# A change to a kernel

A Trainium2 kernel in raw Bass. Each change is traced through the code before it is run; then its result is given, and at the end why.

## The inputs

From the reference program:

~~~python
D_MODEL = 1024
BATCH = 1
SEQ = 512
DEPTH = 2
DEC_BATCH = 8
DEC_SEQ = 1
PAST_LEN = 256
PAGE_SIZE = 128
HEAD_DIM = 64
N_HEADS_A = D_MODEL // HEAD_DIM
N_HEADS_B = D_MODEL // HEAD_DIM
N_KV_B = N_HEADS_B // 4
DILATED = ((128, 1), (512, 4), (2048, 16))
N_DIL = len(DILATED)
BLOCK = 128
ROT_DIM = HEAD_DIM // 4
ROPE_THETA = 500000.0
N_GROUPS = 4
EXPERTS_PER_GROUP = 8
N_EXPERTS = N_GROUPS * EXPERTS_PER_GROUP
TOP_K = 2
D_EXPERT = D_MODEL // 4
N_A_LAYERS = DEPTH // 2
N_B_LAYERS = DEPTH - N_A_LAYERS
SB_BIAS_MIN = 2.0
SB_BIAS_MAX = 8.0
RMS_EPS = 1e-6
NEG_INF = -1e30
kernel_name = "yoco_stickbreak_dilated_hmoe_step"
~~~

The reference program's inputs, by name, type and shape:

~~~text
x_prompt: float32 [1, 512, 1024]
x_sample: float32 [8, 1, 1024]
cache_kv_a: float32 [1, 20, 128, 2, 16, 64]
cache_kv_b1: float32 [8, 128, 2, 4, 64]
cache_kv_b2: float32 [8, 256, 2, 4, 64]
cache_kv_b3: float32 [8, 256, 2, 4, 64]
page_table: int32 [8, 2]
g_attn: float32 [2, 1024]
g_ffn: float32 [2, 1024]
w_qkv_a: float32 [1, 1024, 3072]
w_o_a: float32 [1, 1024, 1024]
sb_bias: float32 [1, 16]
g_kv: float32 [1024]
w_kv_b: float32 [1024, 1536]
k_norm_b: float32 [3, 64]
w_q_b: float32 [1, 1024, 3072]
q_norm_b: float32 [1, 3, 64]
w_o_b: float32 [1, 1024, 1024]
w_router_group: float32 [2, 1024, 4]
b_router_group: float32 [2, 4]
w_router_expert: float32 [2, 1024, 32]
b_router_expert: float32 [2, 32]
w_gate: float32 [2, 32, 1024, 256]
w_up: float32 [2, 32, 1024, 256]
w_down: float32 [2, 32, 256, 1024]
~~~

## The kernel

This version passes the check below. Parts that the changes do not touch are left out, as marked.

~~~python
import math
from contextlib import ExitStack, contextmanager
import numpy as np
import concourse.bass as bass
from concourse import mybir
F32 = mybir.dt.float32
I32 = mybir.dt.int32
ALU = mybir.AluOpType
ACT = mybir.ActivationFunctionType
AX_X = mybir.AxisListType.X
ds = bass.ds
D = 1024
SEQ, DEC = 512, 8
TOK = SEQ + DEC
HALF = TOK // 2
TILES = [(t, 128) for t in range(SEQ // 128)] + [(SEQ // 128, DEC)]
NT = len(TILES)
KT = D // 128
HD = 64
NH = D // HD
NPAIR = NH // 2
# ... lines 22 to 27 left out
NDIL = 3
# ... lines 29 to 31 left out
CAP = 64
# ... lines 33 to 36 left out
CONST = {}
# ... lines 38 to 46 left out
def constants():
    c = np.zeros((128, NCONST), np.float32)
    def put(name, a):
        lo, hi = CONST[name]
# ... lines 51 to 91 left out
class Steps:
    def __init__(self, sem):
        self.sem, self.total, self.n, self.base = sem, 0, 0, 0
# ... lines 95 to 102 left out
    def done(self):
# ... lines 104 to 109 left out
def flat(ap):
    return ap.rearrange("p a b -> p (a b)")
def lay_out(given):
# ... lines 113 to 120 left out
    weights = np.concatenate([given.pop("w_router_group"), given.pop("w_router_expert")], axis=-1)
# ... lines 122 to 124 left out
def build(nc, a, outs):
# ... lines 126 to 134 left out
    with ExitStack() as ctx:
        def sb(name, shape, dt=F32, to=ctx):
            return to.enter_context(nc.sbuf_tensor(name, shape, dt))
        live, ended = [[]], []
        def sem(name):
            live[-1].append(nc.alloc_semaphore(name=name))
            return live[-1][-1]
# ... lines 142 to 147 left out
        def clear_ended():
            while ended:
                nc.clear_and_free_semaphores(ended.pop())
        ps = ctx.enter_context(nc.psum_tensor("ps", [128, 8 * 512], F32))
        def bank(b, n=1):
            return ps[:, 512 * b:512 * (b + n)]
# ... lines 154 to 158 left out
        ident, ones = C("ident"), C("ones")
# ... lines 160 to 173 left out
        def router_of_layer(layer):
            s_r.append(sem(f"router_in{layer}"))
            s_wr.append(sem(f"router_scaled{layer}"))
            s_ahead.append(sem(f"x_turned_ahead{layer}"))
# ... lines 178 to 193 left out
        class Norm:
# ... lines 195 to 201 left out
            def load(self, sp):
                for row, g in zip(self.gb, self.gains):
                    sp.dma_start(row[:, :], g.partition_broadcast(128)).then_inc(self.s_g, 16)
# ... lines 205 to 220 left out
        class OutProjection:
# ... lines 222 to 226 left out
            def load(self, sp, turn, pairs):
                for m in pairs:
                    sp.dma_start(self.w[m], self.w_o[128 * m:128 * m + 128, :]).then_inc(self.s_in[turn], 16)
# ... lines 230 to 240 left out
            def add(self, dve, turn, i, at=6):
# ... lines 242 to 244 left out
                nc.vector.tensor_tensor(xh, xh, bank(at + n)[0:TILES[t][1], :], ALU.add).then_inc(self.s_added, 1)
            def added(self, t):
                return self.total + 2 if t == NT - 1 else self.total - 2 * (NT - 1) + 2 * t + 2
        PIECE = 2 * D
        slots = sb("slots", [128, 12 * PIECE])
        apart = sb("apart", [128, 2, PIECE])
        RING = 20
        NHOME = 12
        APART = (18, 19)
        HOME = (0, 1, 2, 3, 4, 7, 8, 5, 6, 18, 19, 9, 10, 11, 12, 13, 14, 15, 17, 16)
        SIGNALS = 8
# ... lines 256 to 266 left out
        def weights_of_layer(layer):
            s_gin.append([nc.alloc_semaphore(name=f"gate_up_in{s}_{layer}") for s in range(SIGNALS)])
            s_din.append([nc.alloc_semaphore(name=f"down_in{s}_{layer}") for s in range(SIGNALS)])
# ... lines 270 to 278 left out
        UW = HD + KQ
        WB = ARENA + KT * TOK
# ... lines 281 to 286 left out
        def unit_pieces(g):
            lo, hi = WB + g * KT * UW, WB + (g + 1) * KT * UW
# ... lines 289 to 292 left out
        def rows_of_layer(layer):
            s_back.append([nc.alloc_semaphore(name=f"y_back{t}_{layer}") for t in range(NT)])
# ... lines 295 to 306 left out
        xnT = sb("xnT_a", [128, KT, TOK], to=phA)
        EARLY_B = (ARENA + KT * TOK) // PIECE
# ... lines 309 to 312 left out
        wA = sb("wA", [128, 3, KT, 128], to=phA)
        s_w = [sem(f"w_{n}_in") for n in "qkv"]
# ... lines 315 to 318 left out
        wq_all = work[:, 0:KT * D].rearrange("p (n k c) -> p n k c", n=NPAIR, k=KT)
        gain_a = sb("gain_a", [128, KT], to=phA)
        last_norm[0] = norm
        wo_hi = sb("wo_hi", [128, NPAIR // 2, D], to=phA)
        out_a = OutProjection("a", a["w_o_a"][0], [flat(xnT)[:, D * m:D * m + D] for m in range(NPAIR // 2)]
                              + [wo_hi[:, m, :] for m in range(NPAIR // 2)], ((4, 5, 6), (0, 1, 2, 3, 7)))
        OFF = {0: 0, 1: 512, 3: 896, 2: 1024}
        QOFF = {0: 0, 2: 128, 3: 512, 1: 1024}
        DIAGONALS = ((0, 384), (896, 256))
# ... lines 328 to 333 stand in the diff
            nbias = sb("nbias", [128, NH], to=ph)
            sr = work[:, 0:4 * NZ].rearrange("p (x h n) -> p x h n", x=2, h=2)
            beta, rest = sr[:, 0], sr[:, 1]
            w = work[:, 4 * NZ:6 * NZ].rearrange("p (h n) -> p h n", h=2)
            keep = gain_row
            oh_a = wA[:, 1:3].rearrange("p q k n -> p q (k n)")
            osum, junk = oh_a[:, 0, :], flat(qkvT)[:, 0:D]
# ... lines 341 to 345 left out
            spare = wA[:, 0].rearrange("p k n -> p (k n)")
# ... lines 347 to 351 left out
            first_sems = [s_ident, s_xn, s_tp, s_ev, s_tables, s_wq]
            for first in first_sems:
                live[-1].remove(first)
            xn, idle, junk0 = vres[:, 12:14, :], vres[:, 14, 0:640], vres[:, 15, :]
            def rows_of_x(t):
# ... lines 357 to 362 stand in the diff
            s_av, s_oev, s_kvt, s_kve, s_kvo = (sem("av_done"), sem("av_copied"), sem("kv_turned"),
                                                sem("kv_tok_ready"), sem("kv_stored"))
            s_vres = sem("past_v_in")
            s_k = [sem(f"past_k_in{i}") for i in range(3)]
            s_qp, s_qr, s_qst = (sem(n) for n in ("sq_done",
# ... lines 368 to 370 left out
                sem(n) for n in ("sz_done", "sprod_done", "sz_ready", "sexp_ready", "slog_ready", "ssoftplus", "stails", "slogw",
                                 "sweights", "spv_done", "so_ready"))
# ... lines 373 to 378 stand in the diff
                lo, hi = (3 * n, 3 * n + 1) if part == 0 else (3 * n + 1, 3 * n + 3)
                return [u for u in range(lo, hi) if u < len(units)]
            @block.sync
            def _(sp):
                def load_x(t):
                    sp.dma_start(x[0:TILES[t][1], t, :], rows_of_x(t)).then_inc(s_x[t], 16)
                def load_qkv(m, n):
                    sp.dma_start(wA[:, m], a["qkv_pairs_a"][n, m]).then_inc(s_w[m], 16)
# ... lines 387 to 405 left out
                for n in range(NPAIR):
                    for m in range(3):
                        if m == 2 and n in queries:
                            if n == 0:
                                sp.wait_ge(s_qr, 1)
                                sp.dma_start(qa_rows, qrow).then_inc(s_qst, 16)
                                sp.wait_ge(s_qst, 16)
# ... lines 413 to 426 stand in the diff
                    for c in range(2):
                        dst_p = a_prompt[0, 0].rearrange("(t p) c h e -> p t c (h e)", p=128)
                        sp.dma_start(dst_p[:, :, c, 128 * n:128 * n + 128], kv_tok[:, c, 0:4, :]).then_inc(s_kvo, 16)
                        dst_s = a_sample[0, :, 0].rearrange("b c h e -> b c (h e)")
                        sp.dma_start(dst_s[:, c, 128 * n:128 * n + 128], kv_tok[0:DEC, c, 4, :]).then_inc(s_kvo, 16)
                sp.wait_ge(s_scan, 4 * NPAIR)
                norm.load(sp)
                sp.wait_ge(s_zero, 1)
                for r in range(0, 2 * TOK, 128):
                    n = min(128, 2 * TOK - r)
                    sp.dma_start(y_rows[r:r + n, :], gain_row2[0:n, :]).then_inc(s_cleared, 16)
                sp.wait_ge(s_pv, 2)
                sp.wait_ge(s_av, NPAIR)
# ... lines 440 to 442 left out
                sp.wait_ge(s_kvo, 64 * NPAIR)
            @block.tensor
            def _(pe):
                def turn_in(t):
                    rows = TILES[t][1]
                    pe.wait_ge(s_xn, t + 2)
                    if t >= 2:
                        pe.wait_ge(s_ev, t - 1)
# ... lines 451 to 481 stand in the diff
                    nc.tensor.matmul(bank(4), idle[:, 0:128], idle[:, 128:640], start=True, stop=True)
                pe.wait_ge(s_ident, 32)
                for t in range(2):
                    turn_in(t)
                project(0, 0)
                project(1, 0)
                turn_kv(0, 0)
                pe.wait_ge(s_wq, 16)
                for k in range(KT):
                    for q in range(4):
                        last = nc.tensor.matmul(bank(0)[32 * q:32 * q + DEC, 0:256].rearrange("p (n c) -> p n c", n=2), xnT[:, k, SEQ:TOK],
                                                wq_all[:, 2 * q:2 * q + 2, k, :], start=(k == 0), stop=(k == KT - 1))
                last.then_inc(s_qp, 1)
                project(2, 0)
                turn_kv(1, 0)
                def turn_weights(n, h):
                    pe.wait_ge(s_a, 2 * n + h + 1)
                    for c in (0, 1, 3, 2):
                        for b in range(c, 4):
                            o = 1536 * h + OFF[c] + 128 * (b - c)
                            last = nc.tensor.transpose(ps[:, o:o + 128], beta[:, h, QOFF[b] + 128 * c:QOFF[b] + 128 * c + 128], ident)
                    last.then_inc(s_at, 1)
                for n in range(NPAIR):
# ... lines 505 to 510 stand in the diff
                            r = slice(64 * h, 64 * h + 64)
                            o = 1536 * h + QOFF[b]
                            last = nc.tensor.matmul(ps[:, o:o + 128 * b + 128], qkvT[r, 0, 128 * b:128 * b + 128],
                                                    qkvT[r, 1, 0:128 * b + 128], start=True, stop=True)
# ... lines 515 to 528 stand in the diff
                            out_a.product(pe, 0, i)
                        turn_weights(n, 0)
                        out_a.product(pe, 0, 5)
                        out_a.product(pe, 0, 6)
                        turn_weights(n, 1)
                        out_a.product(pe, 0, 7)
                        pe.wait_ge(s_so, 1)
                        pe.wait_ge(out_a.s_added, 8)
                        tails = bank(7)
                        nc.tensor.matmul(tails[:, 0:128], C("tri"), sps[:, 0:128], start=True, stop=False, skip_group_check=True)
                        nc.tensor.matmul(tails[:, 0:128], ones, sps[:, 128:256], start=False, stop=True, skip_group_check=True)
                        nc.tensor.matmul(tails[:, 128:256], C("tri"), sps[:, 128:256], start=True, stop=True,
                                         skip_group_check=True).then_inc(s_ct, 1)
                    pe.wait_ge(s_aev, 2 * n + 2)
                    for c in range(4):
                        for x2 in range(2):
                            lo, hi = max(128 * c, 256 * x2), 256 * x2 + 256
# ... lines 546 to 567 left out
                pe.wait_ge(s_oev, 2 * NPAIR)
# ... lines 569 to 579 left out
                out_a.product(pe, 1, 3)
                pe.wait_ge(s_fin, 1)
                for m in range(NPAIR):
                    for q in range(4):
                        last = nc.tensor.matmul(bank(0)[32 * q:32 * q + DEC, 0:256], oT[:, m, SEQ:TOK],
                                                out_a.w[m][:, 256 * q:256 * q + 256], start=(m == 0), stop=(m == NPAIR - 1))
                last.then_inc(s_op, 1)
                out_a.product(pe, 1, 4)
                out_a.product(pe, 1, 5)
                out_a.product(pe, 1, 6)
                out_a.product(pe, 1, 7)
                pe.wait_ge(s_od, 2)
                pe.wait_ge(s_oa, 2)
                for t in range(2):
                    pe.wait_ge(out_a.s_added, out_a.added(t))
                    turn_tile(t).then_inc(s_ahead[0], 1)
            @block.scalar
# ... lines 597 to 603 stand in the diff
                for t in range(NT):
                    act.wait_ge(s_x[t], 16)
                    first_norm.square(act, t, junk0)
                for m in range(3):
                    for h in range(2):
# ... lines 609 to 614 stand in the diff
                        z = ps[:, 1536 * h:1536 * h + NZ]
# ... lines 616 to 625 stand in the diff
                        nc.scalar.activation(ws[:, :], ws[:, :], ACT.Ln, bias=1.0).then_inc(s_lg, 1)
                    act.wait_ge(s_at, 2 * n + 1)
                    nc.scalar.activation(w[:, 0, :], ps[:, 0:NZ], ACT.Copy).then_inc(s_aev, 1)
                    if n < LAST:
                        for h in range(2):
                            proj_copy(2, n + 1, h)
# ... lines 632 to 635 left out
                for q in range(2):
                    act.wait_ge(s_pv, q + 1)
                    nc.scalar.activation(oh_a[:, q, 512:D], bank(3 * q + 1), ACT.Copy).then_inc(s_oha, 1)
                def square(t):
                    act.wait_ge(out_a.s_added, out_a.added(t))
# ... lines 641 to 643 left out
                for q in range(2, 4):
                    nc.scalar.activation(osum[0:DEC, 256 * q:256 * q + 256], bank(0)[32 * q:32 * q + DEC, 0:256], ACT.Copy).then_inc(s_oa, 1)
# ... lines 646 to 649 left out
            def _(dve):
# ... lines 651 to 680 left out
                nc.vector.tensor_scalar(nbias[:, :], bias[:, :], -1.0, None, ALU.mult).then_inc(s_nb, 1)
                dve_do(nc.vector.memset(keep[:, :], 0.0))
                for n, at in enumerate((0, 384, 896)):
                    ins = nc.vector.tensor_scalar(keep[:, at:at + 128], C("below"), -1.0, 1.0, ALU.mult, ALU.add)
                dve_do(ins)
                def kv_copy(n, c):
                    if n:
                        dve.wait_ge(s_kvo, 64 * n)
                    dve.wait_ge(s_kvt, 2 * n + c + 1)
                    nc.vector.tensor_copy(flat(kv_tok[:, c, 0:4, :]), bank(6)).then_inc(s_kve, 1)
                    nc.vector.tensor_copy(kv_tok[0:DEC, c, 4, :], bank(7)[0:DEC, 0:128]).then_inc(s_kve, 1)
                def past_scores(u):
                    b, c = units[u]
                    dve.wait_ge(s_k[u % 3], 16 * (u // 3 + 1))
                    dve.wait_ge(s_qin[b % QSLOTS], 16 * (b // QSLOTS + 1))
                    if u:
                        dve.wait_ge(s_z, u)
# ... lines 698 to 703 stand in the diff
                    ins = nc.vector.tensor_copy(qrow[:, 256 * q:256 * q + 256], bank(0)[32 * q:32 * q + DEC, 0:256])
                ins.then_inc(s_qr, 1)
                kv_copy(0, 1)
                for n in range(NPAIR):
                    if n == LAST:
# ... lines 709 to 716 left out
                                                       op1=ALU.min).then_inc(s_zz, 1)
                    for u in units_in(n, 0):
                        past_scores(u)
# ... lines 720 to 739 stand in the diff
                                                       op1=ALU.add).then_inc(s_so, 1)
                        out_a.add(dve, 0, 7)
                    dve.wait_ge(s_at, 2 * n + 2)
                    nc.vector.tensor_copy(w[:, 1, :], ps[:, 1536:1536 + NZ]).then_inc(s_aev, 1)
                    if n == LAST:
                        dve.wait_ge(s_ct, 1)
                        nc.vector.tensor_tensor(ws[:, :], zw, bank(7)[:, 0:256], ALU.subtract).then_inc(s_lw, 1)
                    for u in units_in(n, 1):
                        past_scores(u)
                    if n == LAST - 1:
# ... lines 750 to 753 left out
                    for x2 in range(2):
                        nc.vector.tensor_copy(oT[:, n, 256 * x2:256 * x2 + 256],
                                              ps[:, 1280 + 1536 * x2:1536 + 1536 * x2]).then_inc(s_oev, 1)
# ... lines 757 to 764 left out
                nc.vector.tensor_copy(oT[:, :, SEQ:TOK], bank(2)[:, 0:DEC * NPAIR].rearrange("p (n b) -> p n b", b=DEC)).then_inc(s_fin, 1)
# ... lines 766 to 772 left out
                for n, ready, count in ((0, s_od, 2), (1, s_oa, 2)):
                    dve.wait_ge(ready, count)
                    xh = x[0:DEC, NT - 1, 512 * n:512 * n + 512]
                    nc.vector.tensor_tensor(xh, xh, osum[0:DEC, 512 * n:512 * n + 512], ALU.add).then_inc(out_a.s_added, 1)
                dve_do.done()
            @block.gpsimd
            def _(pool):
# ... lines 780 to 790 left out
                                            ).then_inc(signal, 16)
                def next_keys(some):
                    for u in some:
# ... lines 794 to 802 stand in the diff
                        pool.wait_ge(s_sg, 4 * n + 2 * h + 2)
                        for lo, step in DIAGONALS:
# ... lines 805 to 810 stand in the diff
                            past(u, 1)
                    if n == LAST - 2:
                        pool.wait_ge(s_e, len(units))
                        for u in range(6):
                            past(u, 1)
# ... lines 816 to 822 stand in the diff
        def open_ring(sp, sems):
            for s in sems:
                sp.nop().then_inc(s, 1)
        @scoped
        def moe(layer, norm):
            L = str(layer)
# ... lines 829 to 831 left out
            early = (NHOME, EARLY_B)[layer]
            s_gate_up_in, s_down_in = s_gin[layer], s_din[layer]
            with ExitStack() as ph, nc.Block() as block:
                oT_flat = flat(oT)
                xnT = [oT_flat[:, D * w:D * w + D].rearrange("p (k m) -> p k m", k=KT) for w in range(2)]
# ... lines 837 to 848 left out
                def table(half, rows, *shape):
                    lo = taken[half]
# ... lines 851 to 855 left out
                LAST = NE // 2 - 1
# ... lines 857 to 869 left out
                at = table(0, 128, 2 * NT, CAP)
# ... lines 871 to 887 left out
                kept = sb("kept" + L, [128, 2, 2, NT], to=ph)
# ... lines 889 to 979 left out
                def _(sp):
# ... lines 981 to 991 left out
                    if layer == 0:
                        sp.wait_ge(s_cleared, 16 * (-(-2 * TOK // 128)))
# ... lines 994 to 1036 left out
                def _(pe):
# ... lines 1038 to 1078 left out
                    tables(bank(7), at, [lambda rows, c, q=q: who[0:rows, c, q].rearrange("p s i -> p (s i)") for q in range(2)],
                           NE, halves=2).then_inc(s_tab, 1)
# ... lines 1081 to 1120 left out
                    def over_tables():
# ... lines 1122 to 1124 left out
                        tables(bank(7), at, [lambda rows, c: owho[0:rows, c].rearrange("p s i -> p (s i)")], 2 * NOVER).then_inc(s_tab, 1)
# ... lines 1126 to 1140 left out
                def _(act):
                    for t, rows in TILES:
# ... lines 1143 to 1148 left out
                        nc.scalar.activation(xnT[t % 2][:, :, 0:rows], src[:, :, 0:rows], ACT.Copy).then_inc(s_ev, 1)
# ... lines 1150 to 1184 left out
                    nc.scalar.activation(sel_turned[:, 0:SEQ], bank(2), ACT.Copy).then_inc(s_selt, 1)
                    nc.scalar.activation(sel_turned[:, SEQ:TOK], bank(3)[:, 0:DEC], ACT.Copy).then_inc(s_selt, 1)
                    experts(NE // 2 - 1, ROUNDS - 1, 1, last_pair=True)
                    with further_blocks(act) as (m, _):
                        act.wait_ge(s_xt, m + NE + 1)
                        nc.scalar.activation(over_xT[:, :, 0:CAP], bank(2).rearrange("p (k c) -> p k c", k=KT),
                                             ACT.Copy).then_inc(s_xe[0], 1)
# ... lines 1192 to 1197 left out
                def _(dve):
# ... lines 1199 to 1240 left out
                    V.tensor_tensor(g4[:, 2], lg[:, :, 0:NG], st[:, 0, :].unsqueeze(2).to_broadcast([128, NT, NG]),
                                    ALU.subtract).then_inc(s_ex, 1)
                    V.tensor_tensor(st[:, 6, :], st[:, 4, :], st[:, 2, :], ALU.subtract).then_inc(s_ex, 1)
# ... lines 1244 to 1327 left out
                    def experts(v, b, stored=None):
# ... lines 1329 to 1336 left out
                        for q in range(2):
                            dve.wait_ge(s_dn[q], v + 1)
                            copy_y_right(y_last if v is LAST else ysb[b], q).then_inc(s_ye[q], 1)
# ... lines 1340 to 1364 left out
                def _(pool):
# ... lines 1366 to 1368 left out
                    def gather(v):
                        if v >= 2:
                            pool.wait_ge(s_xt, 2 * (v - 1))
                        pool.indirect_dma_start(out=xs[v % 2][:, :], out_offset=None, in_=xn_rows, in_offset=rows_of(idx, 0, v),
                                                bounds_check=TOK - 1, oob_is_err=False).then_inc(s_xs[v % 2], 16)
                    def scatter(v):
                        for q in range(2):
                            pool.wait_ge(s_ye[q], 2 * v + 3)
                        pool.indirect_dma_start(out=y_rows, out_offset=rows_of(idx, 1, v), in_=ysb[v % 2][:, :], in_offset=None,
                                                bounds_check=2 * TOK - 1, oob_is_err=False).then_inc(s_yo[v % 2], 16)
# ... lines 1379 to 1387 left out
                    pool.wait_ge(s_cleared, 16 * (-(-2 * TOK // 128)))
# ... lines 1389 to 1405 left out
                    with further_blocks(pool, over_rows_free, count) as (m, _):
# ... lines 1407 to 1410 left out
                        pool.indirect_dma_start(out=xs[0][0:CAP, :], out_offset=None, in_=xn_rows,
                                                in_offset=bass.IndirectOffsetOnAxis(ap=oidx[:, 0:1], axis=0),
                                                bounds_check=TOK - 1, oob_is_err=False).then_inc(s_xs[0], 16)
# ... lines 1414 to 1416 left out
                        pool.indirect_dma_start(out=y_rows, out_offset=bass.IndirectOffsetOnAxis(ap=oidx[:, 1:2], axis=0),
                                                in_=ysb[0][0:CAP, :], in_offset=None,
                                                bounds_check=2 * TOK - 1, oob_is_err=False).then_inc(o_yo, 16)
# ... lines 1420 to 1425 left out
            with ExitStack() as ph, nc.Block() as block:
# ... lines 1427 to 1464 left out
                def _(act):
                    for k in range(2):
                        nc.scalar.activation(weigh[:, k, :], ident[0:DEC, 0:DEC], ACT.Copy, scale=wts[0:DEC, k, FEW:FEW + 1]).then_inc(s_act, 1)
                    for t in SHARED:
                        act.wait_ge(s_back[layer][t], 32)
                        nc.scalar.activation(far(t), far(t), ACT.Copy, scale=wts[:, 1, t:t + 1]).then_inc(s_act, 1)
                    act.wait_ge(s_sum, NT)
                    for q in range(4):
                        nc.scalar.activation(x[0:DEC, FEW, 256 * q:256 * q + 256], bank(0)[32 * q:32 * q + DEC, 0:256], ACT.Copy).then_inc(s_act, 1)
# ... lines 1474 to 1509 left out
        def layer_b(norm, next_norm):
# ... lines 1511 to 1523 left out
            with ExitStack() as ph, nc.Block() as block:
# ... lines 1525 to 1556 left out
                s_kvo = [sem(f"b_kv_stored{g}") for g in range(NDIL)]
                s_cb, s_xt, s_xc, s_gn, s_gain, s_rso, s_rsi, s_ws, s_proj, s_ev, s_rope, s_kk = (
# ... lines 1559 to 1575 left out
                def _(sp):
                    def next_weights(j, g):
                        sp.wait_ge(s_proj, NCHUNK * (3 * (j - 1) + g) + NT)
                        load_unit(sp, j, g)
                    def store_kv(j, g):
                        sp.wait_ge(s_rope, 3 * j + g + 1)
                        out_p, out_s, rows = kv_out[g]
                        for which, src in ((1, vo[:, j % 2, g]), (0, tok[:, g, 0:4, HD:2 * HD])):
                            dst = out_p[0, :, which, j, :]
                            if g:
                                sp.dma_start(dst.rearrange("(i r) e -> i r e", r=4), src).then_inc(s_kvo[g], 16)
                            else:
                                sp.dma_start(dst, src[:, 3, :]).then_inc(s_kvo[g], 16)
                        for which, c in ((1, 0), (0, HD)):
                            sp.dma_start(out_s[:, 0, which, j, :], tok[0:DEC, g, 4, c:c + HD]).then_inc(s_kvo[g], 16)
                        sp.dma_start(q_rows[g, :, j, :], tok[0:DEC, g, 4, 2 * HD:]).then_inc(s_kvo[g], 16)
# ... lines 1592 to 1625 left out
                    for j in range(NKV):
# ... lines 1627 to 1631 left out
                        else:
                            sp.wait_ge(s_proj, NCHUNK * NDIL * NKV)
# ... lines 1634 to 1639 left out
                        for g in range(2):
                            if j < NKV - 2:
                                next_weights(j + 2, g)
                            elif j == NKV - 2:
                                sp.wait_ge(s_proj, NCHUNK * (3 * (NKV - 1) + g) + NT)
# ... lines 1645 to 1649 left out
                def _(pe):
# ... lines 1651 to 1656 left out
                    def project(j, g, c, between=None):
                        n = 3 * j + g
                        i = NCHUNK * n + c
                        if c == 0:
                            pe.wait_ge(s_ws, 2 * n + 2)
                        if i >= 2:
                            pe.wait_ge(s_ev, i - 1)
                        if c < 4:
                            cols = slice(128 * c, 128 * c + 128) if g == 0 else slice(c, SEQ, 4)
                            if n == 0:
                                pe.wait_ge(s_xc, c + 1)
                            for kt in range(KT):
                                if kt == KT // 2 and between:
                                    between()
                                last = nc.tensor.matmul(bank(i % 2)[:, 0:UW], xT[:, kt, cols], wB[:, g, kt, :],
                                                        start=(kt == 0), stop=(kt == KT - 1))
                        else:
                            if n == 0:
                                pe.wait_ge(s_xc, NT)
                            for kt in range(KT):
                                for q in range(4):
                                    last = nc.tensor.matmul(bank(i % 2)[32 * q:32 * q + DEC, 0:UQ], xT[:, kt, SEQ:TOK],
                                                            wB[:, g, kt, UQ * q:UQ * q + UQ], start=(kt == 0), stop=(kt == KT - 1))
                        last.then_inc(s_proj, 1)
# ... lines 1681 to 1738 left out
                    def weigh(j, i):
# ... lines 1740 to 1745 left out
                        for n, (g, b, lo, o) in enumerate(blocks):
                            cols = slice(b, SEQ, 4) if g else slice(128 * b, 128 * b + 128)
                            v = vo[:, j % 2, g, b if g or lo else b - 1, :]
                            for h in range(2):
                                last = nc.tensor.matmul(bank(2)[64 * h:64 * h + 64, cols], v, pT[:, q % 2, 512 * h + 128 * o:512 * h + 128 * o + 128],
                                                        start=(s == 0 and n == 0), stop=(s == 3 and n == len(blocks) - 1),
                                                        skip_group_check=True)
# ... lines 1753 to 1853 left out
                def _(act):
# ... lines 1855 to 1883 left out
                    def p_copy(j, i):
# ... lines 1885 to 1888 left out
                        lo = 128 if i % 4 == 2 else 0
# ... lines 1890 to 1899 left out
                def _(dve):
# ... lines 1901 to 1980 left out
                    def p_copy(j, i):
# ... lines 1982 to 1985 left out
                        lo = 128 if i % 4 == 2 else 0
# ... lines 1987 to 2144 left out
            with ExitStack() as ph, nc.Block() as block:
# ... lines 2146 to 2178 left out
                def _(pe):
# ... lines 2180 to 2208 left out
                    for q in range(2):
                        for g, lo, hi in ((0, 0, 128),) + tuple((g, 128 + lo, 128 + hi) for g, lo, hi in ranges):
                            for m in range(2):
                                for i in range(4):
                                    last = nc.tensor.matmul(scores_of(q)[32 * i:32 * i + 32, lo:hi], qm[:, m, DEC * g + 4 * q + i, :],
                                                            keysT[:, 4 * q + i, m, lo:hi], start=(m == 0), stop=(m == 1),
                                                            skip_group_check=True)
# ... lines 2216 to 2370 left out
~~~

## The check

Each version is built for the chip and then run in the instruction-level simulator with its race detector on. The run must end, and the outputs must be finite and agree with the reference within bounds. A version can fail by a data race, a semaphore race, a deadlock, NaN or inf, wrong values, a read of memory that it has not written, or a refusal by the build. The simulator fills memory that was never written with NaN and refuses most reads of bytes that still belong to an earlier tile.

## Change 1, to the kernel above

~~~diff
--- before.py
+++ after.py
@@ -328,6 +328,15 @@
         SCANS = ((0, 1024, 0), (1024, 256, 256))
         NZ = 1280
         LAST = NPAIR - 1
+        HK = KT // 2
+        NPROD, NREAD = 7, 5
+        mixed = flat(wo_hi)
+        mix_w = mixed[:, 0:4 * HK * 128].rearrange("p (i k c) -> p i k c", i=4, k=HK)
+        first_p, sum_16, sum_167 = [mixed[:, 4 * HK * 128 + HALF * i:4 * HK * 128 + HALF * (i + 1)] for i in range(3)]
+        mix_x = [flat(apart)[:, HK * HALF * i:HK * HALF * (i + 1)].rearrange("p (k m) -> p k m", k=HK) for i in range(3)]
+        mix_x.append(mixed[:, D * NPAIR // 2 - HK * HALF:].rearrange("p (k m) -> p k m", k=HK))
+        def in_plain(m, n, h):
+            return 2 * m + h + 1 if n == 0 else 6 + 2 * (n - 1) + h + 1
         with ExitStack() as ph, nc.Block() as block:
             qkvT = sb("qkvT", [128, 3, TOK], to=ph)
             kv_tok = sb("kv_tok", [128, 2, NT, 128], to=ph)
@@ -357,6 +366,8 @@
                 return a["x_prompt"][0, 128 * t:128 * t + 128, :] if t < 4 else a["x_sample"][:, 0, :]
             def turned_bank(t):
                 return bank(2 * (t % 2), 2).rearrange("p (k m) -> p k m", k=KT)
+            s_mixx, s_mixw, s_mp, s_ma, s_md = (sem(n) for n in ("tokens_mixed", "weights_mixed", "mixed_products_done",
+                                                                 "mixed_read_act", "mixed_read_dve"))
             s_proj, s_pev, s_qk, s_sg = sem("proj_done"), sem("proj_copied"), sem("scores_done"), sem("sigmoids_ready")
             s_keep, s_nb, s_msk = sem("keep_ready"), sem("bias_negated"), sem("sigmoids_masked")
             s_scan, s_a, s_at, s_aev = sem("rests_scanned"), sem("weights_ready"), sem("weights_turned"), sem("weights_copied")
@@ -373,6 +384,9 @@
             s_ohd, s_oha, s_ot, s_op, s_od, s_oa = (
                 sem(n) for n in ("sheads_copied_dve", "sheads_copied_act", "sheads_turned", "srows_done", "srows_copied_dve",
                                  "srows_copied_act"))
+            early_sems = [s_mixx, s_mixw, s_mp, s_ma, s_md, s_qp, s_qr, s_qst, s_nb]
+            for early in early_sems:
+                live[-1].remove(early)
             s_w0, s_zero, s_tops = sem("sweights_cleared"), sem("zero_row"), sem("tables_read")
             units = [(b, c) for b in range(DEC) for c in range(NCH)]
             def units_in(n, part):
@@ -413,14 +427,19 @@
                             for b in queries[n]:
                                 query(b)
                         if n < LAST:
-                            sp.wait_ge(s_proj, 6 * n + 2 * m + 2)
+                            if n and m < 2:
+                                sp.wait_ge(s_mixw, 4 * n)
+                                sp.wait_ge(s_mp, NPROD * (n - 1) + (3, 6)[m])
+                            else:
+                                sp.wait_ge(s_proj, in_plain(m, n, 1))
                             load_qkv(m, n + 1)
                     if n == LAST:
-                        sp.wait_ge(s_proj, 6 * NPAIR)
-                        out_a.load(sp, 1, range(NPAIR // 2))
-                    if n == 1:
+                        sp.wait_ge(s_mp, NPROD * LAST)
+                        sp.wait_ge(s_md, NREAD * LAST)
                         out_a.load(sp, 0, (4, 5, 6))
                         out_a.load(sp, 1, (7,))
+                        sp.wait_ge(s_proj, in_plain(2, LAST, 1))
+                        out_a.load(sp, 1, range(NPAIR // 2))
                     elif n == 2:
                         load_router(sp, 0)
                     sp.wait_ge(s_kve, 4 * n + 4)
@@ -451,31 +470,62 @@
                     for k in range(KT):
                         last = nc.tensor.transpose(turned_bank(t)[:, k, 0:rows], xn[0:rows, t % 2, k:D:KT], ident[0:rows, 0:rows])
                     last.then_inc(s_tp, 1)
-                def project(m, n):
+                def project(m, n, halves=(0, 1)):
                     pe.wait_ge(s_w[m], 16 * n + 16)
-                    if m == 0 and n:
-                        pe.wait_ge(s_kve, 4 * n)
                     if m == 2:
                         pe.wait_ge(s_kve, 4 * n + 2)
                     half = SEQ // 2 if m == 0 else HALF
-                    for h in range(2):
+                    for h in halves:
+                        if n and h == 1:
+                            pe.wait_ge(s_md, NREAD * n)
                         if m == 0 and n == 0 and h == 1:
                             for t in range(2, NT):
                                 turn_in(t)
                         if n == 0:
                             pe.wait_ge(s_ev, (2, 4)[h] if m == 0 else (3, NT)[h])
                         if m == 1:
-                            pe.wait_ge(s_pev, 6 * n + h + 1)
+                            pe.wait_ge(s_pev, h + 1)
                         for k in range(KT):
                             last = nc.tensor.matmul(bank(6 + h)[:, 0:half], wA[:, m, k, :],
                                                     xnT[:, k, half * h:half * h + half],
                                                     start=(k == 0), stop=(k == KT - 1))
                         last.then_inc(s_proj, 1)
+                def mixed_part(at, weights, tokens, start, stop):
+                    for k in range(HK):
+                        last = nc.tensor.matmul(bank(at)[:, 0:HALF], weights[:, k, :], tokens[:, k, :],
+                                                start=(start and k == 0), stop=(stop and k == HK - 1), skip_group_check=True)
+                    last.then_inc(s_mp, 1)
+                def project_mixed(n):
+                    q, kw = wA[:, 0], wA[:, 1]
+                    x11, x21, x22 = xnT[:, 0:HK, 0:HALF], xnT[:, HK:KT, 0:HALF], xnT[:, HK:KT, HALF:TOK]
+                    a, d = 2 * (n - 1), NREAD * (n - 1)
+                    pe.wait_ge(s_w[0], 16 * n + 16)
+                    pe.wait_ge(s_kve, 4 * n)
+                    mixed_part(7, q[:, 0:HK], x11, True, False)
+                    pe.wait_ge(s_mixw, 4 * n)
+                    pe.wait_ge(s_mixx, 4)
+                    mixed_part(6, mix_w[:, 1], mix_x[1], True, False)
+                    pe.wait_ge(s_ma, a + 1)
+                    mixed_part(7, q[:, HK:KT], x21, False, True)
+                    pe.wait_ge(s_md, d + 1)
+                    mixed_part(6, mix_w[:, 2], mix_x[2], False, False)
+                    pe.wait_ge(s_ma, a + 2)
+                    mixed_part(7, mix_w[:, 0], mix_x[0], True, False)
+                    pe.wait_ge(s_md, d + 2)
+                    pe.wait_ge(s_w[1], 16 * n + 16)
+                    mixed_part(6, kw[:, HK:KT], mix_x[3], False, True)
+                    pe.wait_ge(s_md, d + 3)
+                    mixed_part(7, mix_w[:, 3], x22, False, True)
+                def kv_place(c, n, t):
+                    o = 1536 + NZ if c == 0 and n and t == NT - 1 else 512 * 6 + 128 * t
+                    return ps[0:TILES[t][1], o:o + 128]
                 def turn_kv(c, n):
-                    pe.wait_ge(s_pev, 6 * n + 4 + 2 * c)
+                    if c == 0 and n:
+                        pe.wait_ge(s_md, NREAD * (n - 1) + 4)
+                    else:
+                        pe.wait_ge(s_pev, in_plain(1 + c, n, 1))
                     for t, rows in TILES:
-                        last = nc.tensor.transpose(ps[0:rows, 512 * 6 + 128 * t:512 * 6 + 128 * t + 128],
-                                                   qkvT[:, 1 + c, 128 * t:128 * t + rows], ident)
+                        last = nc.tensor.transpose(kv_place(c, n, t), qkvT[:, 1 + c, 128 * t:128 * t + rows], ident)
                     last.then_inc(s_kvt, 1)
                 pe.wait_ge(s_xn, 1)
                 for _ in range(5):
@@ -505,6 +555,9 @@
                     for b in (3, 2, 0, 1):
                         if n == 0 and b == 3:
                             pe.wait_ge(s_qr, 1)
+                        if b == 3 and n:
+                            pe.wait_ge(s_ma, 2 * n)
+                            pe.wait_ge(s_md, NREAD * n)
                         if b == 1 and n:
                             pe.wait_ge(s_oev, 2 * n)
                         for h in range(2):
@@ -515,14 +568,14 @@
                             if b == 1:
                                 last.then_inc(s_qk, 1)
                     if n < LAST:
-                        project(0, n + 1)
-                        project(1, n + 1)
+                        project_mixed(n + 1)
+                        turn_kv(0, n + 1)
                         turn_weights(n, 0)
-                        turn_kv(0, n + 1)
+                        project(2, n + 1, (0,))
                         turn_weights(n, 1)
-                        project(2, n + 1)
+                        project(2, n + 1, (1,))
                     else:
-                        pe.wait_ge(s_pev, 6 * NPAIR)
+                        pe.wait_ge(s_pev, in_plain(2, LAST, 1))
                         pe.wait_ge(s_kve, 4 * NPAIR)
                         pe.wait_ge(s_oev, 2 * LAST)
                         for i in range(5):
@@ -597,7 +650,7 @@
             def _(act):
                 act_do.on(act)
                 def proj_copy(m, n, h):
-                    act.wait_ge(s_proj, 6 * n + 2 * m + h + 1)
+                    act.wait_ge(s_proj, in_plain(m, n, h))
                     half = SEQ // 2 if m == 0 else HALF
                     nc.scalar.activation(qkvT[:, m, half * h:half * h + half], bank(6 + h)[:, 0:half],
                                          ACT.Copy).then_inc(s_pev, 1)
@@ -609,6 +662,19 @@
                         proj_copy(m, 0, h)
                 act.wait_ge(s_tables, 32)
                 act.wait_ge(s_nb, 1)
+                def keep_first(n):
+                    act.wait_ge(s_mp, NPROD * (n - 1) + 1)
+                    if n > 1:
+                        act.wait_ge(s_md, NREAD * (n - 1))
+                    nc.scalar.activation(first_p, bank(7)[:, 0:HALF], ACT.Copy).then_inc(s_ma, 1)
+                def first_queries(n):
+                    act.wait_ge(s_mp, NPROD * (n - 1) + 3)
+                    nc.scalar.activation(qkvT[:, 0, 0:HALF], bank(7)[:, 0:HALF], ACT.Copy).then_inc(s_ma, 1)
+                def key_copy(n):
+                    act.wait_ge(s_kvo, 64 * n)
+                    act.wait_ge(s_kvt, 2 * n + 1)
+                    nc.scalar.activation(flat(kv_tok[:, 0, 0:4, :]), bank(6), ACT.Copy).then_inc(s_kve, 1)
+                    nc.scalar.activation(kv_tok[0:DEC, 0, 4, :], ps[0:DEC, 1536 + NZ:1536 + NZ + 128], ACT.Copy).then_inc(s_kve, 1)
                 for n in range(NPAIR):
                     for h in range(2):
                         act.wait_ge(s_qk, 2 * n + h + 1)
@@ -616,10 +682,10 @@
                         head = slice(2 * n + h, 2 * n + h + 1)
                         nc.scalar.activation(rest[:, h, :], z, ACT.Sigmoid, bias=nbias[:, head], scale=-SCALE).then_inc(s_sg, 1)
                         nc.scalar.activation(beta[:, h, :], z, ACT.Sigmoid, bias=bias[:, head], scale=SCALE).then_inc(s_sg, 1)
+                        if n < LAST:
+                            (keep_first, first_queries)[h](n + 1)
                     if n < LAST:
-                        for m in range(2):
-                            for h in range(2):
-                                proj_copy(m, n + 1, h)
+                        key_copy(n + 1)
                     else:
                         act.wait_ge(s_zz, 1)
                         act_do(nc.scalar.activation(ws[:, :], ws[:, :], ACT.Exp))
@@ -698,6 +764,21 @@
                     nc.vector.tensor_tensor(prod[:, :], kpast[u % 3], qb[b % QSLOTS], ALU.mult).then_inc(s_e, 1)
                     dve.wait_ge(s_e, u + 1)
                     nc.vector.reduce_sum(zs[:, c, b, :], prod[:, :].rearrange("p (h e) -> p h e", e=HD), AX_X).then_inc(s_z, 1)
+                def read(n, i, out, kept, at):
+                    dve.wait_ge(s_mp, NPROD * (n - 1) + (2, 4, 5, 6, 7)[i])
+                    if i == 0:
+                        dve.wait_ge(s_ma, 2 * n - 1)
+                        if n > 1:
+                            dve.wait_ge(s_md, NREAD * (n - 1))
+                    elif i == 2:
+                        dve.wait_ge(s_md, NREAD * (n - 1) + 2)
+                    nc.vector.tensor_tensor(out, kept, bank(at)[:, 0:HALF], ALU.add).then_inc(s_md, 1)
+                def late_keys(n):
+                    read(n, 2, qkvT[:, 1, HALF:TOK], sum_167, 7)
+                def early_keys(n):
+                    read(n, 3, qkvT[:, 1, 0:HALF], first_p, 6)
+                def late_queries(n):
+                    read(n, 4, qkvT[:, 0, HALF:TOK], sum_16, 7)
                 kv_copy(0, 0)
                 dve.wait_ge(s_qp, 1)
                 for q in range(4):
@@ -720,20 +801,27 @@
                     if n == LAST:
                         out_a.add(dve, 0, 0)
                         out_a.add(dve, 0, 1)
+                    else:
+                        read(n + 1, 0, sum_16, first_p, 6)
                     for h in range(2):
+                        if n < LAST and h == 1:
+                            early_keys(n + 1)
+                            late_queries(n + 1)
                         dve.wait_ge(s_msk, 4 * n + 2 * h + 2)
                         for lo, width, at in SCANS:
                             P = rest[:, h, lo:lo + width][:, ::-1]
                             nc.vector.tensor_tensor_scan(P, P, keep[:, at:at + width][:, ::-1], 1.0, ALU.mult, ALU.add).then_inc(s_scan, 1)
+                            if n < LAST and h == 0 and lo == 0:
+                                read(n + 1, 1, sum_167, first_p, 6)
+                        if n < LAST and h == 0:
+                            late_keys(n + 1)
                         dve.wait_ge(s_scan, 4 * n + 2 * h + 2)
                         A = beta[:, h, 0:NZ - 1]
                         nc.vector.tensor_tensor(A, A, rest[:, h, 1:NZ], ALU.mult).then_inc(s_a, 1)
                         if n == LAST:
                             out_a.add(dve, 0, 2 + 2 * h)
                             out_a.add(dve, 0, 3 + 2 * h)
-                    if n < LAST:
-                        kv_copy(n + 1, 0)
-                    else:
+                    if n == LAST:
                         out_a.add(dve, 0, 6)
                         dve.wait_ge(s_lg, 1)
                         nc.vector.scalar_tensor_tensor(out=sps[:, :], in0=zw, scalar=0.0, in1=ws[:, :], op0=ALU.max,
@@ -794,9 +882,29 @@
                         if u + 3 < len(units):
                             pool.wait_ge(s_e, u + 1)
                             past(u + 3, 0)
+                def mix_tokens():
+                    b11, b12, b21, b22 = [xnT[:, HK * i:HK * i + HK, HALF * j:HALF * j + HALF] for i in range(2) for j in range(2)]
+                    for out, one, other, after in ((0, b12, b11, 0), (2, b22, b12, 0), (1, b22, mix_x[0], 1), (3, b21, mix_x[1], 3)):
+                        if after:
+                            pool.wait_ge(s_mixx, after)
+                        nc.gpsimd.tensor_tensor(mix_x[out], one, other, ALU.subtract).then_inc(s_mixx, 1)
+                def mix_weights(n):
+                    q, kw, done = wA[:, 0], wA[:, 1], 4 * (n - 1)
+                    pool.wait_ge(s_w[0], 16 * n + 16)
+                    pool.wait_ge(s_w[1], 16 * n + 16)
+                    if n > 1:
+                        pool.wait_ge(s_mp, NPROD * (n - 1))
+                    nc.gpsimd.tensor_tensor(mix_w[:, 0], kw[:, 0:HK], kw[:, HK:KT], ALU.add).then_inc(s_mixw, 1)
+                    nc.gpsimd.tensor_tensor(mix_w[:, 2], q[:, 0:HK], kw[:, 0:HK], ALU.subtract).then_inc(s_mixw, 1)
+                    pool.wait_ge(s_mixw, done + 1)
+                    nc.gpsimd.tensor_tensor(mix_w[:, 1], mix_w[:, 0], q[:, 0:HK], ALU.subtract).then_inc(s_mixw, 1)
+                    pool.wait_ge(s_mixw, done + 3)
+                    nc.gpsimd.tensor_tensor(mix_w[:, 3], q[:, HK:KT], mix_w[:, 1], ALU.subtract).then_inc(s_mixw, 1)
                 for u in range(3):
                     past(u, 0)
                 pool.wait_ge(s_ev, NT)
+                mix_tokens()
+                mix_weights(1)
                 for n in range(NPAIR):
                     next_keys(units_in(n, 0))
                     for h in range(2):
@@ -805,6 +913,8 @@
                             d = sr[:, :, h, :].rearrange("p x (k m) -> p x k m", m=128)[:, :, lo // 128:lo // 128 + step // 128 + 1:step // 128, :]
                             nc.gpsimd.tensor_tensor(d, d, C("below").unsqueeze(1).unsqueeze(1).to_broadcast([128, 2, 2, 128]),
                                                     ALU.mult).then_inc(s_msk, 1)
+                    if n + 2 < NPAIR:
+                        mix_weights(n + 2)
                     next_keys(units_in(n, 1))
                     if 1 <= n < LAST - 1:
                         for u in (4 + 2 * n, 5 + 2 * n):
@@ -816,7 +926,7 @@
                 pool.drain()
                 for t in range(NT - 2):
                     norm.power(pool, t)
-                nc.clear_and_free_semaphores(first_sems)
+                nc.clear_and_free_semaphores(first_sems + early_sems)
                 pool_do.done()
         phA.close()
         ended.append(live.pop())
~~~

### Trace

1. The hunks, in order.
- 328: views `mix_w`, `first_p`, `sum_16`, `sum_167`, `mix_x[3]` in `wo_hi`; `mix_x[0..2]` in `apart`; `in_plain`.
- 357, 373, 816: five new semaphores; `early_sems`, including `s_qp, s_qr, s_qst, s_nb`, are cleared by Pool.
- 413: SP waits for `wA` reloads; loads of `out_a.w[4..7]` move to LAST.
- 451: `project` by halves, `project_mixed` in banks 6 and 7, `kv_place` at column 2816.
- 505: new waits before the scores; new PE order.
- 597 to 616: ACT `keep_first`, `first_queries`, `key_copy`.
- 698, 720: DVE `read`; `kv_copy(n + 1, 0)` removed.
- 794, 805: Pool `mix_tokens`, `mix_weights`.

2. Layout. HK = 4, HALF = 260, `mixed` has 4096 columns. `mix_w` is 0:2048, `first_p` 2048:2308, `sum_16` 2308:2568, `sum_167` 2568:2828, `mix_x[3]` 3056:4096. No overlap. `apart` gives 3120 of 4096 columns. Whether prefetches into `apart` begin during this phase lies in lines left out.

3. Algebra. With q1, q2, k1, k2 the weight halves: mix_w0 = k1+k2, mix_w1 = k1+k2−q1, mix_w2 = q1−k1, mix_w3 = q2−mix_w1; mix_x0 = b12−b11, mix_x2 = b22−b12, mix_x1 = b22−mix_x0, mix_x3 = b21−mix_x1. These are Winograd's S and T terms, with T4 negated.
- Early queries: q1·b11 + q2·b21.
- Late keys: P1+P6+P7+P5.
- Early keys: P1+P6+P7+k2·(b21−T2).
- Late queries: P1+P6+P5+S4·b22.

All four match. Early queries now cover 0:260 and late ones 260:520, so 0:512 is written.

4. Written-bits. Product 1 starts bank 7, 3 adds; 5 restarts it, 7 adds. Bank 6 holds 2 (start), 4, 6. The Trainium skill, PSUM page, says a `first_mm` clears only its own bank and permits a synchronised read mid-group. No other PE write falls inside `project_mixed`.

5. Bank and buffer waits, round n (a = 2n−2, d = 5n−5).
- Product 3 waits `s_ma` a+1, ACT's read of bank 7. Product 4 waits d+1, product 5 a+2, product 6 d+2, product 7 d+3. Each follows the reader of its bank.
- Product 1: `s_kve` 4n. For n = 1 this is `kv_copy(0,1)`. Increments run key(n) 4n+1, 4n+2, value(n) 4n+3, 4n+4. Can ACT and DVE increments interleave? Value copy n follows `turn_kv(1,n)`, behind `project(2,n)`, which waits 4n+2. `key_copy(n+1)` waits `s_kvo` 64(n+1), behind SP's `s_kve` 4n+4. Fixed order.
- `first_p` is overwritten at n > 1 after `s_md` 5(n−1), all prior reads. `sum_167` is written by read 1 after product 4, behind d+1, behind that same count. Read 2 waits d+2; read 4 waits product 7, behind d+3.
- Writes to `qkvT` q and k follow products issued after the scores. The Trainium skill, TensorE page, states matmuls end in program order.

6. `kv_place`: 1536+1280 = 2816, columns 2816:2944, bank 5. This is inside the weighted-value region 1280+1536 : 3072, which the passing code reads with `s_oev`. `turn_kv(0,n+1)` follows `pe.wait_ge(s_oev, 2 * n)` in the scores of trip n, so the earlier DVE copy is done. The value matmuls of trip n overwrite it later; before them `project(2,n+1,(0,))` waits `s_kve` 4(n+1)+2, closing ACT's read.

Is the sigmoid read of `ps[:, 1536:2816]`, which touches bank 5, finished? `turn_kv` waits `s_md` d+4, behind product 6, behind product 5, behind `first_queries`. ACT issues that after both h = 1 sigmoids, and the PSUM page calls ScalarE's queue strict FIFO; this rests on an ACT instruction following an ACT read, with no explicit wait. `turn_weights(n,1)` writes bank 5 after the `s_kve` wait of `project(2,..,(0,))`. DVE's copy of `w[:,1]` follows `s_at` 2n+2, after that.

7. `turn_kv(0,n)` into bank 6: d+4 is `early_keys`, bank 6's last reader, and covers both key halves. `project(2,n,(1,))` into bank 7 waits 5n, `late_queries`. `in_plain`: n = 0 gives 1..6, n = 1 gives 7, 8, n = 7 gives 19, 20, matching two projections a round.

8. Deadlock, trip 0. Pool: `mix_tokens`, `mix_weights(1)` need `s_w` 32, loaded by SP after `s_proj` 2 and 4. Then the masks. DVE: read 0 (product 2, `s_ma` 1), `s_msk` 2, scan, read 1, read 2 (product 5, after `first_queries`), `s_a` 1, reads 3 and 4, `s_msk` 4. PE needs `s_md` values only in that order and `s_a` only after `turn_kv`. ACT's `key_copy(1)` needs `s_kvo` 64.

SP trip 1: m = 0 waits `s_mixw` 4, `s_mp` 3; m = 1 waits `s_mp` 6; m = 2 waits `s_proj` 8. `project(2,1)` needs `s_kve` 6, needing `s_kvo` 64 from SP trip 0, already issued. `mix_weights(2)` waits `s_w` 48 and `s_mp` 7 in Pool trip 0, before `next_keys(units_in(0,1))`; both arrive without those keys. Trip 7: `s_mp` 49, `s_md` 35 are the totals. No cycle in the printed lines; query-load waits are left out.

9. `wA` reloads. Slot 0 is last read by product 3, slot 1 by product 6, and both by Pool, covered by `s_mixw` 4n. Trip 0's reload follows `project`. `mix_w` is rewritten after `s_mp` 7(n−1). PE waits `s_mixw` 4n for products 2 onward.

10. `wo_hi` loads at LAST: `s_mp` 49 covers PE reads, `s_md` 35 DVE reads and, through read 0 of round 7, ACT's write of `first_p`. Pool's writes precede the products. The `elif n == 2` now hangs on `if n == LAST` and still fires once.

11. Pool chains. Order of increments: mix_x0, x2, x1, x3; waits 1 and 3 fit. `mix_w1` waits done+1, `mix_w3` done+3. All operands are in SBUF. DVE reads take one PSUM input. `pool.wait_ge(s_ev, NT)` covers `xnT`.

12. The clear. Pool clears `early_sems` at its end; is each last wait on another engine ordered before it? Last waits: PE `s_ma` 14, `s_md` 35 before scores 7; ACT `s_mp` 45 and `s_nb` before sigmoids of trip 7; DVE `s_mp` 49 before `s_md` 35. Pool waits `s_sg` 32, behind all of these. SP's `s_qr`, `s_qst`, `s_mixw` waits precede `wA` loads that Pool or PE awaited. SP's `s_mp` 49 and `s_md` 35 at LAST remain. The clear follows `norm.power(pool, t)`. A norm of the tile needs ACT's `square(t)`, which waits `out_a.s_added`, behind products using weights that SP loads after those waits. The body of `power` is left out, so that link is not printed.

13. Weighing. Algebra, bits, counts and banks hold; no certain fault appears. The riskiest new access is the transpose into bank 5 at column 2816, closed by `s_oev` 2n before and `s_kve` 4n+2 after. Residual risks are the clear against SP's last waits, the reuse of `apart`, and the sigmoid read ordered only through ACT's queue. The forecast is a pass.

Verdict before the run: it passes the check (chance of passing: 70 in 100).

### Result

The version passed the check. It also gave the right result on a Trainium2 chip.

## Why change 1 passed

A near version failed with a data race:

~~~text
PsumBankConflict: PSUM bank conflict (core 0): Activation READ(ps) and the earlier PE WRITE(ps) both use PSUM bank 2, partitions 0-31, and nothing orders them: the earlier instruction is PE instruction #186 and engine Activation is only synchronized with PE instructions through #176.
Prior Instruction I-443 :  PE Matmult out=[dt.float32@ps_set+1152:[[4096, 128], [1, 128]]] in=[dt.float32@cst_set:[[973, 128], [1, 128]], dt.float32@slots_set+17152:[[24576, 128], [1, 128]]] start_tensor_calc=True stop_tensor_calc=True is_transpose=True tile_size=(128, 128) tile_position=(0, 0)  update:S[weights_turned]++1
[cut]
~~~

From that version to this one:

~~~diff
--- before.py
+++ after.py
@@ -518,5 +518,5 @@
                     mixed_part(7, mix_w[:, 3], x22, False, True)
                 def kv_place(c, n, t):
-                    o = NZ if c == 0 and n and t == NT - 1 else 512 * 6 + 128 * t
+                    o = 1536 + NZ if c == 0 and n and t == NT - 1 else 512 * 6 + 128 * t
                     return ps[0:TILES[t][1], o:o + 128]
                 def turn_kv(c, n):
@@ -675,5 +675,5 @@
                     act.wait_ge(s_kvt, 2 * n + 1)
                     nc.scalar.activation(flat(kv_tok[:, 0, 0:4, :]), bank(6), ACT.Copy).then_inc(s_kve, 1)
-                    nc.scalar.activation(kv_tok[0:DEC, 0, 4, :], ps[0:DEC, NZ:NZ + 128], ACT.Copy).then_inc(s_kve, 1)
+                    nc.scalar.activation(kv_tok[0:DEC, 0, 4, :], ps[0:DEC, 1536 + NZ:1536 + NZ + 128], ACT.Copy).then_inc(s_kve, 1)
                 for n in range(NPAIR):
                     for h in range(2):
~~~

The weakest place is the sample keys' transpose: `kv_place` puts it in a spare PSUM slot, which ACT reads in `key_copy` after only `act.wait_ge(s_kvt, 2 * n + 1)`. The Trainium skill, PSUM page, states that two engines in one bank × quadrant collide even at different addresses; the message applies the same rule.

In the near version `o = NZ` gives columns 1280:1408, bank 2 (1024:1536). PE goes from `turn_kv(0, n + 1)` to `turn_weights(n, 0)` with no wait on `s_kve`. Its last transpose (c = 2, b = 3) writes at 1024+128 = 1152 and increments `s_at`: I-443, `ps_set+1152`, `weights_turned`. It issues 4+3+1+2 = 10 transposes, matching #176 to #186. The message is cut before it names the ACT reader, but the code fixes it: between its `s_kvt` wait and its `s_at` wait, ACT's only read of bank 2 is the `ps[0:DEC, NZ:NZ + 128]` copy, whose 8 rows lie in partitions 0-31.

Here `o = 1536 + NZ` gives 2816:2944, bank 5 (2560:3072). `turn_weights(n, 0)` writes 0:1280, banks 0 to 2 only. The next writer of bank 5 is `turn_weights(n, 1)` (1536:2816), which stands behind `project(2, n + 1, (0,))` and its `pe.wait_ge(s_kve, 4 * n + 2)`; that count, 4(n+1)+2 in this call, includes both copies of `key_copy(n + 1)`. That wait and that PE order keep it right.

The trace in hindsight. Step 6 decided it: column 2816, bank 5, and `turn_weights(n,1)` behind the `s_kve` wait. It did not state that `turn_weights(n,0)`, the only PE work before that wait, ends at column 1280 and so misses bank 5. Left-out lines carried step 2 (`apart`), step 5 (value copy and `turn_kv(1,n)` for n ≥ 1), step 6 (value matmuls), step 8 (query loads) and step 12 (`norm.power`). The simulator run raised nothing on `apart`, the clear of `early_sems` or the sigmoid read ordered through ACT's queue; for the chip, only its correct result speaks.

To carry over. When a change parks a PE output in spare PSUM columns for another engine to read, convert the columns to bank and quadrant and list every PE write between the producer and PE's wait for that reader. None that the reader's own wait does not cover may touch that bank × quadrant, even at other columns.
